# Re-pacing the prologue and first chunk: query-weight load in two column halves, x normalisation moved earlier, later GLU transposes, six early expert heads instead of seven, fewer side rows

A Trainium2 kernel in raw Bass, reviewed for correctness before it was run.

## The reference

~~~python
import jax, jax.numpy as jnp
from jax import lax
import numpy as np
D_MODEL = 1024
BATCH = 1
SEQ = 1024
DEPTH = 1
MIX_WIDTH = D_MODEL
ATTN_HEADS = 8
HEAD_DIM = 64
ATTN_WIDTH = ATTN_HEADS * HEAD_DIM
CONV_WIDTH = MIX_WIDTH - ATTN_WIDTH
CONV_KERNEL = 31
IN_COLS = 3 * ATTN_WIDTH + 2 * CONV_WIDTH
Q_BLOCK = 128
PEER_HEADS = 8
PEER_KEY_DIM = 128
PEER_HALF = PEER_KEY_DIM // 2
N_KEYS = 128
N_EXPERTS = N_KEYS * N_KEYS
PEER_TOPK = 16
PEER_CHUNK = 128
EPS = 1e-6
kernel_name = "hymba_sbattn_conformer_peer"
def rms_norm(x, g):
    xf = x.astype(jnp.float32)
    y = xf * lax.rsqrt(jnp.mean(xf * xf, axis=-1, keepdims=True) + EPS)
    return (y * g.astype(jnp.float32)).astype(x.dtype)
def layer_norm(x, g, b):
    xf = x.astype(jnp.float32)
    mu = jnp.mean(xf, axis=-1, keepdims=True)
    xc = xf - mu
    var = jnp.mean(xc * xc, axis=-1, keepdims=True)
    y = xc * lax.rsqrt(var + EPS) * g.astype(jnp.float32) + b.astype(jnp.float32)
    return y.astype(x.dtype)
def stick_breaking_attention(q, k, v):
    B, H, S, hd = q.shape
    qf, kf, vf = q.astype(jnp.float32), k.astype(jnp.float32), v.astype(jnp.float32)
    scale = hd ** -0.5
    key_pos = jnp.arange(S)
    n_blocks = S // Q_BLOCK
    def block(i):
        start = i * Q_BLOCK
        qb = lax.dynamic_slice_in_dim(qf, start, Q_BLOCK, axis=2)
        z = jnp.einsum('bhqd,bhkd->bhqk', qb, kf) * scale
        q_pos = start + jnp.arange(Q_BLOCK)
        mask = key_pos[None, :] < q_pos[:, None]
        log_keep = jnp.where(mask, jax.nn.log_sigmoid(-z), 0.0)
        later = lax.cumsum(log_keep, axis=3, reverse=True) - log_keep
        att = jnp.where(mask, jnp.exp(jax.nn.log_sigmoid(z) + later), 0.0)
        return jnp.einsum('bhqk,bhkd->bhqd', att, vf)
    out = lax.map(block, jnp.arange(n_blocks))
    out = out.transpose(1, 2, 0, 3, 4).reshape(B, H, S, hd)
    return out.astype(q.dtype)
def conformer_conv(u, conv_w, conv_b, ln_g, ln_b):
    a, gate = jnp.split(u, 2, axis=-1)
    h = a * jax.nn.sigmoid(gate)
    h = lax.conv_general_dilated(
        h, conv_w[:, None, :], window_strides=(1,),
        padding=[(CONV_KERNEL - 1, 0)],
        dimension_numbers=('NWC', 'WIO', 'NWC'),
        feature_group_count=CONV_WIDTH) + conv_b
    h = layer_norm(h, ln_g, ln_b)
    return jax.nn.silu(h)
def hybrid_mixer(x, norm_g, w_in, q_norm_g, k_norm_g, attn_out_g, conv_w, conv_b,
                 conv_ln_g, conv_ln_b, w_out):
    B, S, _ = x.shape
    xn = rms_norm(x, norm_g)
    proj = jnp.einsum('bsd,de->bse', xn, w_in)
    q, k, v, c = jnp.split(proj, [ATTN_WIDTH, 2 * ATTN_WIDTH, 3 * ATTN_WIDTH], axis=-1)
    q = rms_norm(q.reshape(B, S, ATTN_HEADS, HEAD_DIM), q_norm_g).transpose(0, 2, 1, 3)
    k = rms_norm(k.reshape(B, S, ATTN_HEADS, HEAD_DIM), k_norm_g).transpose(0, 2, 1, 3)
    v = v.reshape(B, S, ATTN_HEADS, HEAD_DIM).transpose(0, 2, 1, 3)
    o_attn = stick_breaking_attention(q, k, v).transpose(0, 2, 1, 3).reshape(B, S, ATTN_WIDTH)
    o_attn = rms_norm(o_attn, attn_out_g)
    o_conv = conformer_conv(c, conv_w, conv_b, conv_ln_g, conv_ln_b)
    mixed = jnp.concatenate([o_attn, o_conv], axis=-1)
    return x + jnp.einsum('bse,ed->bsd', mixed, w_out)
def peer_ffn(xn, wq, sub_k1, sub_k2, u_tab, v_tab):
    B, S, D = xn.shape
    xt = xn.reshape(-1, PEER_CHUNK, D)
    k1 = sub_k1.astype(jnp.float32)
    k2 = sub_k2.astype(jnp.float32)
    def chunk(xc):
        qh = jnp.einsum('cd,de->ce', xc, wq).reshape(-1, PEER_HEADS, PEER_KEY_DIM).astype(jnp.float32)
        s1 = jnp.einsum('chd,hnd->chn', qh[..., :PEER_HALF], k1)
        s2 = jnp.einsum('chd,hnd->chn', qh[..., PEER_HALF:], k2)
        v1, i1 = lax.top_k(s1, PEER_TOPK)
        v2, i2 = lax.top_k(s2, PEER_TOPK)
        cand = (v1[..., :, None] + v2[..., None, :]).reshape(-1, PEER_HEADS, PEER_TOPK * PEER_TOPK)
        cidx = (i1[..., :, None] * N_KEYS + i2[..., None, :]).reshape(-1, PEER_HEADS, PEER_TOPK * PEER_TOPK)
        top_s, pos = lax.top_k(cand, PEER_TOPK)
        experts = jnp.take_along_axis(cidx, pos, axis=-1)
        gates = jax.nn.softmax(top_s, axis=-1)
        u_sel = u_tab[experts]
        act = jax.nn.gelu(jnp.einsum('chkd,cd->chk', u_sel, xc).astype(jnp.float32), approximate=False)
        w = (gates * act).astype(xc.dtype)
        v_sel = v_tab[experts]
        return jnp.einsum('chk,chkd->cd', w, v_sel)
    y = lax.map(chunk, xt)
    return y.reshape(B, S, D)
def setup_inputs(seed: int = 0) -> dict:
    key = jax.random.key(seed)
    ks = jax.random.split(key, 16)
    f32 = jnp.float32
    n = lambda k, shape, s: (jax.random.normal(k, shape, f32) * s)
    gain = lambda k, shape: 1.0 + 0.01 * jax.random.normal(k, shape, f32)
    return {
        "x": jax.random.normal(ks[0], (BATCH, SEQ, D_MODEL), f32),
        "norm_mix_g": gain(ks[1], (DEPTH, D_MODEL)),
        "w_in": n(ks[2], (DEPTH, D_MODEL, IN_COLS), D_MODEL ** -0.5),
        "q_norm_g": gain(ks[3], (DEPTH, HEAD_DIM)),
        "k_norm_g": gain(ks[4], (DEPTH, HEAD_DIM)),
        "attn_out_g": gain(ks[5], (DEPTH, ATTN_WIDTH)),
        "conv_w": n(ks[6], (DEPTH, CONV_KERNEL, CONV_WIDTH), CONV_KERNEL ** -0.5),
        "conv_b": n(ks[7], (DEPTH, CONV_WIDTH), 0.01),
        "conv_ln_g": gain(ks[8], (DEPTH, CONV_WIDTH)),
        "conv_ln_b": n(ks[9], (DEPTH, CONV_WIDTH), 0.01),
        "w_out": n(ks[10], (DEPTH, MIX_WIDTH, D_MODEL), MIX_WIDTH ** -0.5),
        "norm_ffn_g": gain(ks[11], (DEPTH, D_MODEL)),
        "peer_wq": n(ks[12], (DEPTH, D_MODEL, PEER_HEADS * PEER_KEY_DIM), D_MODEL ** -0.5),
        "peer_k1": n(ks[13], (DEPTH, PEER_HEADS, N_KEYS, PEER_HALF), PEER_HALF ** -0.5),
        "peer_k2": n(ks[14], (DEPTH, PEER_HEADS, N_KEYS, PEER_HALF), PEER_HALF ** -0.5),
        "peer_u": n(jax.random.fold_in(ks[15], 0), (DEPTH, N_EXPERTS, D_MODEL), D_MODEL ** -0.5),
        "peer_v": n(jax.random.fold_in(ks[15], 1), (DEPTH, N_EXPERTS, D_MODEL), PEER_HEADS ** -0.5),
    }
def reference(x, norm_mix_g, w_in, q_norm_g, k_norm_g, attn_out_g, conv_w, conv_b,
              conv_ln_g, conv_ln_b, w_out, norm_ffn_g, peer_wq, peer_k1, peer_k2,
              peer_u, peer_v):
    h = x
    for l in range(DEPTH):
        h = hybrid_mixer(h, norm_mix_g[l], w_in[l], q_norm_g[l], k_norm_g[l], attn_out_g[l],
                         conv_w[l], conv_b[l], conv_ln_g[l], conv_ln_b[l], w_out[l])
        h = h + peer_ffn(rms_norm(h, norm_ffn_g[l]), peer_wq[l], peer_k1[l], peer_k2[l],
                         peer_u[l], peer_v[l])
    return h
_drawn_inputs = setup_inputs
def setup_inputs(seed=0):
    import zlib
    import numpy as np
    out = dict(_drawn_inputs(seed))
    spreads = {}
    factors = {'norm_mix_g': 3.718,
     'q_norm_g': 6.516,
     'k_norm_g': 7.229,
     'attn_out_g': 23.767,
     'conv_b': 13.901,
     'conv_ln_g': 33.823,
     'conv_ln_b': 34.447,
     'norm_ffn_g': 21.361}
    for name, (base, spread) in spreads.items():
        noise = np.random.default_rng([zlib.crc32(name.encode()), seed]).standard_normal(out[name].shape)
        drawn = base * np.exp(spread * noise) if base else spread * noise
        out[name] = __import__('jax').numpy.asarray(drawn.astype(out[name].dtype))
    for name, factor in factors.items():
        out[name] = (out[name] * factor).astype(out[name].dtype)
    return out
~~~

## The kernel before

This version passed the check below.

Parts that the change does not touch are left out, as marked.

~~~python
import numpy as np
import concourse.bass as bass
from concourse import mybir
F32 = mybir.dt.float32
BF16 = mybir.dt.bfloat16
I32 = mybir.dt.int32
U32 = mybir.dt.uint32
ALU = mybir.AluOpType
ACT = mybir.ActivationFunctionType
AXX = mybir.AxisListType.X
P = 128
SEQ, D = 1024, 1024
CHUNKS = SEQ // P
KT_D = D // P
HEADS, HD = 8, 64
AW = HEADS * HD
CW = D - AW
AB = AW // P
CB = CW // P
TAPS = 31
HALO = TAPS - 1
COLS = 3 * AW + 2 * CW
BANK = 512
PH, TOPK, NKEYS = 8, 16, 128
HALF = 64
ROWS = PH * TOPK
EPS = 1e-6
NEG = -1.0e30
LOWEST = -3.0e38
RING = {"u": 6, "v": 7}
EARLY = 7 * TOPK
EARLY_RING = 8
LAG = 20
SLOTS = ROWS
DIAGS = 8
SPREAD = TOPK + 1
ADD_H = (LAG + 4, LAG + 8)
FULL, STUB = 4, 4
WIDE = FULL * TOPK
CANDS = WIDE + (TOPK - FULL) * STUB
ATT0, ATT_STEP = 0, 5
ATT_SOFT, ATT_SUM, ATT_EXP = 2, 4, 5
ATT_T0, ATT_T1, ATT_USE = 6, 7, 8
ATT_END = ATT0 + ATT_STEP * (HEADS - 1) + ATT_USE
UNITS = 2 * HEADS
LEAD = 7
OWN_TAPS = 8
CONV_T, LN_STAT, LN_SCALE, CONV_BACK = (ATT_END + n for n in (-1, 0, 2, 3))
O_MEAN, O_NORM, O_T = (ATT_END + n for n in (1, 2, 3))
MIX, MIX_SLOTS = ATT_END + 6, 16
H_ADD, H_MEAN, H_NORM, H_T = (MIX + MIX_SLOTS + n for n in (0, 1, 3, 4))
QUERY, QUERY_SLOTS = H_T + 2, 18
QUERIED = (QUERY + QUERY_SLOTS // 2 + 1, QUERY + QUERY_SLOTS + 1)
SCORE = (QUERIED[0] + 1, QUERIED[0] + 2, QUERIED[1] + 1, QUERIED[1] + 2)
SEARCH = tuple(SCORE[1] + 1 + 2 * n for n in range(5)) + tuple(SCORE[3] + 1 + 2 * n for n in range(5))
CAND = SEARCH[-1] + 1
BEST = tuple(CAND + 3 + n for n in range(10))
SHIFT, SPLIT, LOOK = BEST[-1] + 1, BEST[-1] + 1, BEST[-1] + 2
LOOKS = 8
EXPERTS = LOOK + LOOKS
GATES = EXPERTS + 1
FRONT_SLOTS = GATES + 1
EARLY_TAPS = range(TAPS - OWN_TAPS)
TAP_SLOTS = ([ATT_END + 5 + n * (SEARCH[0] - ATT_END - 5) // len(EARLY_TAPS) for n in EARLY_TAPS]
             + [ATT0 + ATT_SUM + 2 + ATT_STEP * n for n in range(OWN_TAPS)])
KEY_HALVES = 2 * PH
assert len(TAP_SLOTS) == TAPS and TAP_SLOTS[-1] < CONV_T and FRONT_SLOTS <= SLOTS
def spread(view, dims):
    return bass.AP(view.tensor, view.offset, [list(view.ap[0])] + [list(d) for d in dims])
def row_of(c, e):
    return ROWS * c + e
def hold(eng, sem, value, passed):
# ... lines 73 to 90 left out
def build(nc, x, norm_mix_g, w_in, q_norm_g, k_norm_g, attn_out_g, conv_w, conv_b, conv_ln_g,
          conv_ln_b, w_out, norm_ffn_g, peer_wq, peer_k1, peer_k2, peer_u, peer_v, out):
    keep = Map(nc, nc.sbuf_base)
    ident = keep.tile("ident", [P, P], F32)
    ident_b = keep.tile("ident_b", [P, P], BF16)
    mask = keep.tile("mask", [P, P], BF16)
    kT = keep.tile("kT", [P, AB, SEQ], F32)
    vals = keep.tile("vals", [P, CHUNKS, AW], F32)
    keys_T = keep.tile("keys_T", [P, PH, NKEYS], F32)
    NVEC = KT_D + 4 * CB + 2
    vec = keep.tile("vec", [P, NVEC], F32)
    counting = keep.tile("counting", [P, TOPK, PH], BF16)
    taps = keep.tile("taps", [P, CB, TAPS], F32)
    w_kept = keep.tile("w_kept", [P, KT_D, D], F32)
    actT = keep.tile("actT", [P, KT_D, P], F32)
    qT = keep.tile("qT", [P, AB, P], F32)
    conv_in = keep.tile("conv_in", [P, CB, HALO + P], F32)
    acc = keep.tile("acc", [P, CB, P], F32)
    h_res = keep.tile("h_res", [P, D], F32)
    g_ffn = keep.tile("g_ffn", [P, D], F32)
    hn_next = keep.tile("hn_next", [P, D], F32)
    stat = keep.tile("stat", [P, 8], F32)
    gate_sum = keep.tile("gate_sum", [P, 2, PH], F32)
    experts = [keep.tile(f"experts{n}", [P, ROWS], I32) for n in range(2)]
    gates = [keep.tile(f"gates{n}", [P, ROWS], F32) for n in range(2)]
    dots = keep.tile("dots", [P, ROWS], F32)
    late = Map(nc, keep.at)
    wo_sb = late.tile("wo_sb", [P, KT_D, D], F32)
    wq_sb = late.tile("wq_sb", [P, KT_D, D], F32)
    log_keep = [late.tile(f"log_keep{n}", [P, SEQ], F32) for n in range(2)]
    relu_z = [late.tile(f"relu_z{n}", [P, SEQ], F32) for n in range(2)]
    top_v = late.tile("top_v", [P, PH, 2, TOPK], F32)
    top_i = late.tile("top_i", [P, PH, 2, TOPK], U32)
    best_v = late.tile("best_v", [P, PH, TOPK], F32)
    best_i = late.tile("best_i", [P, PH, TOPK], U32)
# ... lines 126 to 132 left out
    qT_spill = nc.dram_tensor("qT_spill", [CHUNKS, P, AW], F32, kind="Internal").ap()
    hT_spill = nc.dram_tensor("hT_spill", [P, CB, HALO + SEQ], F32, kind="Internal").ap()
    psum = nc.alloc_psum_tensor("psum", [P, 8, BANK], F32)
    S = Shared()
# ... lines 137 to 151 left out
    S.row_in = {kind: [nc.alloc_semaphore(f"{kind}_in{n}") for n in range(RING[kind])] for kind in "uv"}
    S.early_in = [nc.alloc_semaphore(f"early_in{n}") for n in range(EARLY_RING)]
    S.dotted = nc.alloc_semaphore("dotted")
    W = Scratch(log_keep[1][:, :].rearrange("p (h t) -> p h t", t=P), log_keep[0][:, 0:PH * CANDS],
                [r[:, :] for r in relu_z], top_v, top_i, best_v, best_i)
    S.q_in = nc.alloc_semaphore("q_in")
    S.c_in = nc.alloc_semaphore("c_in")
    S.wo_loaded = nc.alloc_semaphore("wo_loaded")
    S.tapped = nc.alloc_semaphore("tapped")
    S.conv_T = nc.alloc_semaphore("conv_T")
    S.bn_done = nc.alloc_semaphore("bn_done")
    S.ln_done = nc.alloc_semaphore("ln_done")
    S.ln_eps = nc.alloc_semaphore("ln_eps")
    S.ln_rooted = nc.alloc_semaphore("ln_rooted")
    S.ln_recip = nc.alloc_semaphore("ln_recip")
    S.cn_done = nc.alloc_semaphore("cn_done")
    S.cT_ready = nc.alloc_semaphore("cT_ready")
    S.swished = nc.alloc_semaphore("swished")
    S.z_ready = nc.alloc_semaphore("z_ready")
    S.abs_done = nc.alloc_semaphore("abs_done")
    S.exp_done = nc.alloc_semaphore("exp_done")
    S.ln_done1 = nc.alloc_semaphore("ln_done1")
    S.relu_done = nc.alloc_semaphore("relu_done")
    S.summed = nc.alloc_semaphore("summed")
    S.stick = nc.alloc_semaphore("stick")
    S.att_done = nc.alloc_semaphore("att_done")
    S.att_T = nc.alloc_semaphore("att_T")
    S.att_copied = nc.alloc_semaphore("att_copied")
    S.attended = nc.alloc_semaphore("attended")
    S.o_squared = nc.alloc_semaphore("o_squared")
    S.o_meaned = nc.alloc_semaphore("o_meaned")
    S.o_rooted = nc.alloc_semaphore("o_rooted")
    S.o_recip = nc.alloc_semaphore("o_recip")
    S.o_normed = nc.alloc_semaphore("o_normed")
    S.o_T = nc.alloc_semaphore("o_T")
    S.o_copied = nc.alloc_semaphore("o_copied")
    S.wq_loaded = nc.alloc_semaphore("wq_loaded")
    S.g_loaded = nc.alloc_semaphore("g_loaded")
    S.x_in = nc.alloc_semaphore("x_in")
    S.mixed = nc.alloc_semaphore("mixed")
    S.h_done = nc.alloc_semaphore("h_done")
    S.h_squared = nc.alloc_semaphore("h_squared")
    S.h_meaned = nc.alloc_semaphore("h_meaned")
    S.h_rooted = nc.alloc_semaphore("h_rooted")
    S.h_recip = nc.alloc_semaphore("h_recip")
    S.h_normed = nc.alloc_semaphore("h_normed")
    S.h_T = nc.alloc_semaphore("h_T")
    S.h_copied = nc.alloc_semaphore("h_copied")
    S.queried = nc.alloc_semaphore("queried")
    S.queries_copied = nc.alloc_semaphore("queries_copied")
    S.scored = nc.alloc_semaphore("scored")
    S.top8 = nc.alloc_semaphore("top8")
    S.index8 = nc.alloc_semaphore("index8")
    S.replaced = nc.alloc_semaphore("replaced")
    S.top16 = nc.alloc_semaphore("top16")
    S.index16 = nc.alloc_semaphore("index16")
    S.top_floated = nc.alloc_semaphore("top_floated")
    S.cand_done = nc.alloc_semaphore("cand_done")
    S.best8 = nc.alloc_semaphore("best8")
    S.bindex8 = nc.alloc_semaphore("bindex8")
    S.breplaced = nc.alloc_semaphore("breplaced")
    S.best16 = nc.alloc_semaphore("best16")
    S.bindex16 = nc.alloc_semaphore("bindex16")
    S.split = nc.alloc_semaphore("split")
    S.split_i = nc.alloc_semaphore("split_i")
    S.split_t = nc.alloc_semaphore("split_t")
    S.split_j = nc.alloc_semaphore("split_j")
    S.matched = nc.alloc_semaphore("matched")
    S.picked = nc.alloc_semaphore("picked")
    S.folded = nc.alloc_semaphore("folded")
    S.looked = nc.alloc_semaphore("looked")
    S.experts_done = nc.alloc_semaphore("experts_done")
    S.g_shifted = nc.alloc_semaphore("g_shifted")
    S.g_exped = nc.alloc_semaphore("g_exped")
    S.g_summed = nc.alloc_semaphore("g_summed")
    S.g_recip = nc.alloc_semaphore("g_recip")
    S.gates_done = nc.alloc_semaphore("gates_done")
    S.taken = nc.alloc_semaphore("taken")
    S.row_added = nc.alloc_semaphore("row_added")
    S.weighted = nc.alloc_semaphore("weighted")
    S.dve_passed = nc.alloc_semaphore("dve_passed")
# ... lines 233 to 240 left out
def phase0(block, nc, S, base, psum, ident, ident_b, mask, kT, vals, keys_T, w_kept, wo_sb, wq_sb, actT, qT,
# ... lines 242 to 245 left out
    GROUPS = COLS // BANK
    Q, K, V, A, G = range(GROUPS)
    ORDER = (A, G, Q, K, V)
    w_sb = m.tile("w_sb", [P, GROUPS, KT_D, BANK], F32)
    x_in = m.tile("x_in", [P, D], F32)
    xn = m.tile("xn", [P, D], F32)
    xnT = m.tile("xnT", [P, KT_D, P], F32)
    squares = m.tile("squares", [P, 2 * AW], F32)
    qn, kn = squares[:, 0:AW], squares[:, AW:]
    qT_out = m.tile("qT_out", [P, AW], F32)
    sig = m.tile("sig", [P, CW], F32)
    glu = m.tile("glu", [P, CW], F32)
    hT_out = m.tile("hT_out", [P, CB, P], F32)
    rows = m.tile("rows", [P, P], F32)
    taps_turn = Map(nc, m.at)
    taps_row = m.tile("taps_row", [TAPS, CW], F32)
    keys = S.g_ffn[:, :].rearrange("p (h a d) -> p h a d", h=PH, a=2)
    x_stat = m.tile("x_stat", [P, 4], F32)
    qk_stat = m.tile("qk_stat", [P, 4, 2 * HEADS], F32)
    soft = S.hn_next
    relu_attT = S.h_res
    bn = m.tile("first_bn", [P, 6], F32)
    ln_stat = m.tile("first_ln_stat", [P, 8], F32)
    spare = vals[:, CHUNKS - 2:, :].rearrange("p c n -> p (c n)")
    wide = m.tile("first_wide", [P, SEQ], F32)[:, :]
    W = Scratch(spare.rearrange("p (h t) -> p h t", t=P), spare[:, 0:PH * CANDS], [wide, wide],
                taps_turn.tile("first_top_v", [P, PH, 2, TOPK], F32), taps_turn.tile("first_top_i", [P, PH, 2, TOPK], U32),
                m.tile("first_best_v", [P, PH, TOPK], F32), m.tile("first_best_i", [P, PH, TOPK], U32))
    assert m.at <= nc.sbuf_usable_end
    NVEC = vec.shape[1]
    ps = [psum[:, b, :] for b in (0, 1, 4, 4, 1)]
    z_ps = psum[:, 2:4, :].rearrange("p b n -> p (b n)")
    X, Y = psum[:, 2, :], psum[:, 3, :]
# ... lines 279 to 298 left out
    NSMALL = 8
    LAST = CHUNKS - 1
# ... lines 301 to 306 left out
    def _(sp):
# ... lines 308 to 342 left out
        store_h(0)
        sp.dma_start(w_kept[:, :, :], w_out[0].rearrange("(k p) n -> p k n", p=P)).then_inc(S.wo_loaded, 16)
        next_x(1)
        store_q(0)
# ... lines 347 to 351 left out
        sp.dma_start(S.h_res[:, :], x[0, 0:P, :]).then_inc(S.x_in, 16)
        sp.wait_ge(S.tapped, TAPS * CB)
        sp.wait_ge(hT_stored, 32)
        sp.dma_start(conv_in[:, :, :], hT_spill[:, :, P:2 * P + HALO]).then_inc(S.c_in, 16)
        store_q(1)
        sp.wait_ge(qT_stored, 32)
        sp.dma_start(qT[:, :, :].rearrange("p b t -> p (b t)"), qT_spill[1]).then_inc(S.q_in, 16)
        sp.wait_ge(S.mixed, 1)
        sp.dma_start(w_kept[:, :, :], peer_wq[0].rearrange("(k p) n -> p k n", p=P)).then_inc(S.wq_loaded, 16)
        for i in range(2, CHUNKS):
            store_h(i)
            if i < LAST - 1:
                next_x(i + 1)
            if i == LAST:
                sp.wait_ge(projected[G], CHUNKS)
                sp.dma_start(wo_sb[:, :, :], w_out[0].rearrange("(k p) n -> p k n", p=P)).then_inc(S.wo_loaded, 16)
            store_q(i)
        sp.wait_ge(projected[K], CHUNKS)
        sp.dma_start(wq_sb[:, :, :], peer_wq[0].rearrange("(k p) n -> p k n", p=P)).then_inc(S.wq_loaded, 16)
        sp.wait_ge(qT_stored, 16 * CHUNKS)
        sp.wait_ge(hT_stored, 16 * CHUNKS)
# ... lines 373 to 396 left out
    def _(pe):
# ... lines 398 to 410 left out
        def transpose_x(i):
# ... lines 412 to 414 left out
            for k in range(KT_D):
                last = nc.tensor.transpose((tA, tB)[k // 4][:, (k % 4) * P:(k % 4 + 1) * P],
                                           xn[:, k * P:(k + 1) * P], ident[:, :])
                if k % 4 == 3:
                    last.then_inc(xT_ready, 1)
        def project(i, g, half=None):
            if i == 0 and half != 1:
                pe.wait_ge(w_loaded[g], 16)
# ... lines 423 to 478 left out
        def first_transpose_conv():
            pe.wait_ge(S.tapped, TAPS * CB)
            pe.wait_ge(keys_copied, 2)
            for c in range(CB):
                last = nc.tensor.transpose(X[:, c * P:(c + 1) * P], acc[:, c, :], ident[:, :])
            last.then_inc(S.conv_T, 1)
# ... lines 485 to 490 left out
        def first_transpose_conv_back():
            pe.wait_ge(S.cn_done, 1)
            for c in range(CB):
                last = nc.tensor.transpose(tC[:, c * P:(c + 1) * P], cn[:, c * P:(c + 1) * P], ident[:, :])
            last.then_inc(S.cT_ready, 1)
        mix, transpose_h, query, score_keys = tensor_front(nc, pe, S, W, (z_ps, z_ps), w_kept, w_kept)
        def chunk(i, after_g=None, after_q=None, after_k=None, inside_v=None):
            project(i, A)
            project(i, G)
            if after_g:
                after_g()
            project(i, Q, 0)
            transpose_glu(i)
            project(i, Q, 1)
            if after_q:
                after_q()
            project(i, K)
            if after_k:
                after_k()
            if i < LAST:
                transpose_x(i + 1)
            project(i, V, 0)
            if inside_v:
                inside_v()
            project(i, V, 1)
        def attend_first():
            first_attend()
            transpose_keys()
        def turn_back():
            first_transpose_o()
            first_transpose_conv()
# ... lines 522 to 535 left out
        for n in range(MIX_SLOTS):
            mix(0, n)
        project(2, A)
        transpose_h(0)
        project(2, G, 0)
        query_first()
        project(2, G, 1)
        project(2, Q, 0)
        score_first()
        pe.wait_ge(S.swished, CB)
        transpose_glu(2)
        project(2, Q, 1)
        project(2, K)
        transpose_x(3)
        project(2, V)
        transpose_qk(2)
        for i in range(3, CHUNKS):
            chunk(i)
            transpose_qk(i)
    @block.scalar
    def _(act):
        def square_x(i):
            act.wait_ge(x_loaded, 16 * (i + 1))
            if not isinstance(i, int) or i:
                act.wait_ge(xT_ready, 2 * i)
                act.wait_ge(x_meaned, i)
            nc.scalar.activation(xn[:, :], x_in[:, :], ACT.Square, accum_out=x_stat[:, 0:1]).then_inc(x_squared, 1)
        def root_x(i):
            act.wait_ge(x_meaned, i + 1)
            if not isinstance(i, int) or i:
# ... lines 566 to 576 left out
        def square_qk(i, parts=(Q, K)):
            for g in parts:
# ... lines 579 to 582 left out
                nc.scalar.activation(squares[:, n * AW:(n + 1) * AW], ps[g], ACT.Square).then_inc(qk_squared, 1)
        def gate(i):
            act.wait_ge(projected[G], i + 1)
            if not isinstance(i, int) or i:
# ... lines 587 to 600 left out
        def copy_qk(i):
# ... lines 602 to 609 left out
            nc.scalar.activation(kT[:, :, bass.ds(i * P, P)], ps[K].rearrange("p (b t) -> p b t", b=AB),
                                 ACT.Copy, scale=g_k).then_inc(kT_copied, 1)
        def copy_glu(i):
            act.wait_ge(hT_ready, i + 1)
            if not isinstance(i, int) or i:
# ... lines 615 to 651 left out
        def first_swish():
            act.wait_ge(S.cT_ready, 1)
            for c in range(CB):
                nc.scalar.activation(actT[:, AB + c, :], tC[:, c * P:(c + 1) * P], ACT.Silu,
                                     bias=b_ln[:, c:c + 1], scale=g_ln[:, c:c + 1]).then_inc(S.swished, 1)
        square_h, root_h, copy_h, copy_queries, exp_gates = scalar_front(nc, act, S, W, (z_ps, z_ps))
        def chunk(i):
            gate(i)
            copy_glu(i)
            if i < LAST:
                square_x(i + 1)
                root_x(i + 1)
            square_qk(i)
            root_qk(i)
            if i == 0:
                copy_qk(0)
            copy_v(i)
            if i < LAST:
                copy_xT(i + 1)
            if i:
                copy_qk(i)
        nc.scalar.preload_act_table(ACT.Sqrt)
        square_x(0)
        root_x(0)
        copy_xT(0)
        chunk(0)
        first_soften()
        first_weigh()
        gate(1)
        first_copy_weights()
        copy_glu(1)
        square_x(2)
        root_x(2)
        square_qk(1, (Q,))
        first_rms()
        square_qk(1, (K,))
        first_copy_o()
        first_root_ln()
        root_qk(1)
        first_swish()
        copy_v(1)
        copy_xT(2)
        copy_qk(1)
        square_h(0)
        root_h(0)
        copy_h(0)
        copy_queries(0, 0)
        copy_queries(0, 1)
        for i in range(2, CHUNKS):
            chunk(i)
            if i == 4:
                exp_gates(0)
    @block.vector
    def _(dve):
        def norm_x(i):
            dve.wait_ge(x_squared, i + 1)
            if not isinstance(i, int) or i:
# ... lines 709 to 729 left out
        def scale_qk(i):
# ... lines 731 to 735 left out
            for n, (g, to, done, used) in enumerate(((Q, qn, q_normed, qT_ready), (K, kn, k_normed, kT_ready))):
                if not isinstance(i, int) or i:
                    dve.wait_ge(used, i)
                nc.vector.tensor_tensor(to[:, :].rearrange("p (h d) -> p h d", d=HD),
                                        ps[g].rearrange("p (h d) -> p h d", d=HD),
                                        spread(qk_stat[:, 3, n * HEADS:], [[1, HEADS], [0, HD]]),
                                        ALU.mult).then_inc(done, 1)
        def glu_(i):
            dve.wait_ge(gated, i + 1)
            dve.wait_ge(projected[A], i + 1)
# ... lines 746 to 764 left out
        def first_convolve(f, t):
# ... lines 766 to 771 left out
            else:
                dve.wait_ge(S.tapped, (TAPS * f + t) * CB)
            for c in range(CB):
                if t == 0:
                    nc.vector.tensor_scalar(acc[:, c, :], conv_in[:, c, 0:P], taps[:, c, 0:1],
                                            b_conv[:, c:c + 1], ALU.mult, ALU.add).then_inc(S.tapped, 1)
                else:
                    nc.vector.scalar_tensor_tensor(out=acc[:, c, :], in0=conv_in[:, c, t:t + P],
                                                   scalar=taps[:, c, t:t + 1], in1=acc[:, c, :],
                                                   op0=ALU.mult, op1=ALU.add).then_inc(S.tapped, 1)
        def convolve_first(f, lo, hi):
            for t in range(lo, hi):
                first_convolve(f, t)
# ... lines 785 to 798 left out
        def hn_go_live():
            dve.wait_ge(S.h_normed, 1)
            nc.vector.tensor_copy(hn, S.hn_next[:, :]).then_inc(S.taken, 1)
        def dot_early(lo, hi):
            for e in range(lo, hi):
                if e == 0:
                    dve.wait_ge(S.taken, 1)
                dve.wait_ge(S.early_in[e % EARLY_RING], 16 * (e // EARLY_RING + 1))
                row = w_kept[:, e % EARLY_RING, :]
                nc.vector.tensor_tensor_reduce(out=row, in0=row, in1=hn, scale=1.0, scalar=0.0,
                                               op0=ALU.mult, op1=ALU.add,
                                               accum_out=S.dots[:, e:e + 1]).then_inc(S.dotted, 1)
        norm_x(0)
        dve.wait_ge(setup_T, 1)
        nc.vector.tensor_copy(vec[:, :], tC[:, 0:NVEC]).then_inc(setup_copied, 1)
        nc.vector.tensor_copy(taps[:, :, :], tC[:, P:P + CB * 32].rearrange("p (c t) -> p c t", t=32)[:, :, 0:TAPS]).then_inc(setup_copied, 1)
        glu_(0)
        norm_x(1)
        convolve_first(0, 0, 7)
        norm_qk(0)
        scale_qk(0)
        convolve_first(0, 7, 17)
        first_accumulate()
        convolve_first(0, 17, 21)
        glu_(1)
        norm_x(2)
        convolve_first(0, 21, 26)
        first_norm_o()
        dve.wait_ge(keys_turned, 1)
        for t, bank in enumerate((X, Y)):
            nc.vector.tensor_copy(keys_T[:, 4 * t:4 * t + 4, :],
                                  bank.rearrange("p (h n) -> p h n", n=NKEYS)).then_inc(keys_copied, 1)
        convolve_first(0, 26, TAPS)
        first_ln()
        norm_qk(1)
        scale_qk(1)
        convolve_first(1, 0, 10)
        add_residual(0)
        mean_h(0)
        norm_h(0)
        convolve_first(1, 10, 25)
        for stage in range(5):
            search_keys(0, 2 * stage)
        glu_(2)
        norm_x(3)
        for stage in range(5):
            search_keys(0, 2 * stage + 1)
        norm_qk(2)
        scale_qk(2)
        for n in range(3):
            add_candidates(0, n)
        for n in range(10):
            search_candidates(0, n)
        shift_gates(0)
        glu_(3)
        norm_x(4)
        split_positions(0)
        for n in range(LOOKS):
            look_up(0, n)
        number_experts(0)
        hn_go_live()
        norm_qk(3)
        scale_qk(3)
        convolve_first(1, 25, TAPS)
        for i, lo in zip(range(4, CHUNKS), range(0, EARLY, 28)):
            dot_early(lo, lo + 10)
            glu_(i)
            if i < LAST:
                norm_x(i + 1)
            dot_early(lo + 10, lo + 20)
            norm_qk(i)
            scale_qk(i)
            dot_early(lo + 20, lo + 28)
            if i == 5:
                finish_gates(0)
def tensor_front(nc, pe, S, W, z, wo_sb, wq_sb):
    def mix(f, n):
        if n == 0:
            pe.wait_ge(S.stick, UNITS * (f + 1))
            pe.wait_ge(S.o_copied, AB * (f + 1))
            pe.wait_ge(S.swished, CB * (f + 1))
            pe.wait_ge(S.wo_loaded, 32 if later(f) else 16)
        total = 2 * KT_D
        for m in range(total * n // MIX_SLOTS, total * (n + 1) // MIX_SLOTS):
            j, k = m // KT_D, m % KT_D
            product = nc.tensor.matmul(z[0][:, j * BANK:(j + 1) * BANK], S.actT[:, k, :],
                                       wo_sb[:, k, j * BANK:(j + 1) * BANK], start=k == 0, stop=k == KT_D - 1)
            if m == total - 1:
                product.then_inc(S.mixed, 1)
    def transpose_h(f):
# ... lines 889 to 891 left out
            if k % 4 == 3:
                last.then_inc(S.h_T, 1)
    def query(f, n):
        if n == 0:
            pe.wait_ge(S.h_copied, 2 * (f + 1))
            pe.wait_ge(S.h_done, f + 1)
            pe.wait_ge(S.wq_loaded, 32 if later(f) else 16)
        total = PH * KT_D
        for m in range(total * n // QUERY_SLOTS, total * (n + 1) // QUERY_SLOTS):
            h, k = m // KT_D, m % KT_D
            product = nc.tensor.matmul(z[0][:, h * P:(h + 1) * P], wq_sb[:, k, h * P:(h + 1) * P],
                                       S.actT[:, k, :], start=k == 0, stop=k == KT_D - 1)
            if m in (total // 2 - 1, total - 1):
                product.then_inc(S.queried, 1)
    def score_keys(f, pair):
        bank = z[1 - pair // 2]
        if pair < 2 and z[0] is not z[1]:
# ... lines 909 to 914 left out
        for h in (2 * pair, 2 * pair + 1):
            for half in range(2):
                at, rows = half * BANK + h % 4 * NKEYS, slice(half * HALF, (half + 1) * HALF)
                last = nc.tensor.matmul(bank[:, at:at + NKEYS], W.queries[rows, h, :], S.keys_T[rows, h, :],
                                        start=True, stop=True)
        last.then_inc(S.scored, 1)
# ... lines 921 to 950 left out
def vector_front(nc, dve, S, W, z, rows_through):
# ... lines 952 to 1009 left out
    BY_RANK = [[PH, TOPK], [1, PH]]
    OF_HEADS = [[1, TOPK], [TOPK, PH]]
# ... lines 1012 to 1046 left out
    def shift_gates(f):
# ... lines 1048 to 1050 left out
        nc.vector.tensor_tensor(S.gates[f % 2][:, :].rearrange("p (h k) -> p h k", k=TOPK), W.best_v[:, :, :],
                                spread(W.best_v[:, 0, 0:1], [[TOPK, PH], [0, TOPK]]), ALU.subtract).then_inc(S.g_shifted, 1)
    def split_positions(f):
        dve.wait_ge(S.bindex16, PH * (f + 1))
        pos = W.best_i[:, :, :].rearrange("p h k -> p (h k)")
# ... lines 1056 to 1071 left out
    EVERY_SOURCE = [[ROWS, TOPK], [PH, TOPK], [1, PH]]
    OF_SOURCE = [[PH, TOPK], [0, TOPK], [1, PH]]
# ... lines 1074 to 1129 left out
def phase1(block, nc, S, W, base, psum, ident, ident_b, mask, kT, vals, keys_T, w_kept, wo_sb, wq_sb, actT, qT,
# ... lines 1131 to 1133 left out
    ring_v = m.tile("ring_v", [P, RING["v"] - 1, D], F32)
    slots = {"u": [w_kept[:, n, :] for n in range(RING["u"])],
             "v": [ring_v[:, n, :] for n in range(RING["v"] - 1)] + [w_kept[:, KT_D - 1, :]]}
    diag = m.tile("diag", [P, DIAGS, P], F32)
    small = Map(nc, m.at)
    bn = small.tile("bn", [P, 6], F32)
    ln_stat = small.tile("ln_stat", [P, 8], F32)
    dots = S.dots
    geld = small.tile("geld", [P, ROWS], F32)
    weights = small.tile("weights", [P, ROWS], F32)
# ... lines 1144 to 1155 left out
    TAP_OPS = TAPS * CB
# ... lines 1157 to 1159 left out
    weighted, row_added = S.weighted, S.row_added
    pool_passed = sem("pool_passed")
    side_added = sem("side_added")
    FIRST, TAIL = 0, CHUNKS - 1
    CAUGHT = ROWS - LAG
    first_at = {4 + e * (SLOTS - 5) // CAUGHT: e for e in range(CAUGHT)}
    SIDE = ([row_of(FIRST, e) for e in range(CAUGHT) if e % 5 in (1, 3)]
            + [row_of(TAIL, e) for e in range(ROWS - LAG, ROWS) if e % 4 == 3])
    FIRST_SIDES = len([n for n in SIDE if n < ROWS])
    y_side = w_kept[:, KT_D - 2, :]
    in_side = lambda c, e: row_of(c, e) in SIDE
    def pe_rows(n):
        return n + 1 - len([t for t in SIDE if t <= n])
    def slot(kind, n):
        return slots[kind][n % RING[kind]]
    def landed(kind, n):
        earlier = EARLY if kind == "u" else 0
        return row_in[kind][n % RING[kind]], 16 * ((n - earlier) // RING[kind] + 1)
    def slot_before(kind, n):
        before = n - RING[kind]
        if kind == "u" and before < EARLY:
            return max(e for e in range(EARLY) if e % EARLY_RING == n % RING["u"])
        return before
    def u_at(c, s):
        if c != FIRST:
            return s
        e = EARLY + s // 2
        return e if s % 2 == 0 and e < ROWS else None
    def v_at(c, s):
        if c == FIRST:
            return (FIRST, first_at[s]) if s in first_at else None
        return (c, s - LAG) if s >= LAG else (c - 1, s - LAG + ROWS)
    def diagonal_at(c, s):
        if c == FIRST and s < SLOTS - LAG + SPREAD:
            return (FIRST, first_at[s + LAG - SPREAD]) if s + LAG - SPREAD in first_at else None
        return (c, s - SPREAD) if s >= SPREAD else (c - 1, s - SPREAD + ROWS)
    def heads_ended(c, s):
        if c == FIRST:
            h = EARLY // TOPK + s // (2 * TOPK) - 1
            return [h] if s and s % (2 * TOPK) == 0 and h < PH - 1 else []
        return [s // TOPK - 1] if s and s % TOPK == 0 else []
    def units_of(f):
        keys = (f + 1) * P
        return ((0, BANK, keys), (1, 0, BANK)) if keys > BANK else ((1, 0, keys),)
    def bounds(f, u):
        return {n: (lo, hi) for n, lo, hi in units_of(f)}[u]
    def z_of(f, a, u):
        lo, hi = bounds(f, u)
        return z_bank[u if f >= 4 else a % 2][:, 0:hi - lo]
    def counts(f):
        return 1 if f >= 4 else 2
# ... lines 1211 to 1274 left out
    def _(pe):
# ... lines 1276 to 1334 left out
        def add_h(c, j):
            pe.wait_ge(S.h_done, c + 1)
            nc.tensor.matmul(y_ps[:, j * BANK:(j + 1) * BANK], ident[:, :],
                             S.h_res[:, j * BANK:(j + 1) * BANK], start=False, stop=False).then_inc(h_added, 1)
        def add_row(c, e):
            n = row_of(c, e)
# ... lines 1341 to 1399 left out
    def _(act):
# ... lines 1401 to 1456 left out
        def swish(f):
# ... lines 1458 to 1460 left out
            for c in range(CB):
                nc.scalar.activation(actT[:, AB + c, :], z_bank[1][:, c * P:(c + 1) * P], ACT.Silu,
                                     bias=b_ln[:, c:c + 1], scale=g_ln[:, c:c + 1]).then_inc(S.swished, 1)
        def gelu(c, w):
            act.wait_ge(dotted, ROWS * c + TOPK * (w + 1))
# ... lines 1466 to 1476 left out
        def copy_y(c):
            act.wait_ge(S.taken, c + 2)
            for j in range(2):
# ... lines 1480 to 1482 left out
                else:
                    act.wait_ge(row_added, pe_rows(ROWS * (c + 1) - 1))
                nc.scalar.activation(y_out[:, at], y_ps[:, at], ACT.Copy).then_inc(y_copied, 1)
        def front(f, s):
            two = f >= 4
# ... lines 1488 to 1524 left out
        def step(c, f):
            for s in range(SLOTS):
                if c is not None:
                    if s == 0 and later(c):
                        gelu(c - 1, PH - 1)
                    for w in heads_ended(c, s):
                        gelu(c, w)
                    if s == LAG and c > FIRST + 1:
                        copy_y(c - 1)
                    d = diagonal_at(c, s)
                    if d is not None and not in_side(*d):
                        spread_weight(*d)
                attends = f is not None and later(f) and s % TOPK == 0 and s + LEAD < ATT_END
                attends_next = f is not None and f + 1 < CHUNKS and s == SLOTS - LEAD + 1
                if attends or attends_next:
                    nc.scalar.preload_act_table_set("natural_log_exp_and_others")
                front_slot(f, s)
        for h in range(EARLY // TOPK):
            gelu(FIRST, h)
        over_chunks(step)
        gelu(CHUNKS - 1, PH - 1)
        for e in range(ROWS - SPREAD, ROWS):
            if not in_side(TAIL, e):
                spread_weight(TAIL, e)
    @block.vector
    def _(dve):
        (add_residual, mean_h, norm_h, search_keys, add_candidates, search_candidates, shift_gates,
         split_positions, look_up, number_experts, finish_gates) = vector_front(nc, dve, S, W, (z_ps, w_ps), pe_rows)
        def accumulate(f, a, u):
            lo, hi = bounds(f, u)
            l, r, done = S.log_keep[a % 2], S.relu_z[a % 2], UNITS * f + 2 * a + u + 1
            dve.wait_ge(S.ln_done1, done)
            dve.wait_ge(S.relu_done, done)
            back = slice(hi - 1, lo - 1 if lo else None, -1)
            carry = 0.0
            if u and f >= 4:
# ... lines 1561 to 1563 left out
            dve.wait_ge(S.summed, done)
            nc.vector.tensor_tensor(r[:, lo:hi], z_of(f, a, u), l[:, lo:hi], ALU.subtract).then_inc(S.stick, counts(f))
        def mean_o(f):
            dve.wait_ge(S.o_squared, f + 1)
# ... lines 1568 to 1577 left out
        def convolve(f, t):
# ... lines 1579 to 1582 left out
            else:
                dve.wait_ge(S.tapped, TAP_OPS * f + t * CB)
            for c in range(CB):
                if t == 0:
# ... lines 1587 to 1631 left out
        def weigh_rows(c, h):
# ... lines 1633 to 1635 left out
            if later(c):
                dve.wait_ge(diagonal, pe_rows(row_of(c - 1, (h + 1) * TOPK) - 1))
            at = slice(h * TOPK, (h + 1) * TOPK)
            nc.vector.tensor_tensor(weights[:, at], geld[:, at], S.gates[c % 2][:, at], ALU.mult).then_inc(weighted, 1)
        def add_row_aside(n):
            at = SIDE[n]
            e, row = at % ROWS, slot("v", at)
            dve.wait_ge(*landed("v", at))
            if n:
                dve.wait_ge(side_added, n)
# ... lines 1646 to 1650 left out
        def end_first_y():
            dve.wait_ge(S.taken, FIRST + 2)
            dve.wait_ge(side_added, FIRST_SIDES)
            for j in range(2):
                at = slice(j * BANK, (j + 1) * BANK)
                if j == 0:
                    dve.wait_ge(half_added, FIRST + 1)
                else:
                    dve.wait_ge(row_added, pe_rows(ROWS - 1))
                nc.vector.tensor_tensor(y_out[:, at], y_ps[:, at], y_side[:, at], ALU.add).then_inc(y_copied, 1)
        def end_y():
            dve.wait_ge(row_added, pe_rows(CHUNKS * ROWS - 1))
            dve.wait_ge(side_added, len(SIDE))
            dve.wait_ge(y_stored, 16 * (CHUNKS - 1))
            nc.vector.tensor_tensor(y_out[:, :], y_ps, y_side, ALU.add).then_inc(y_copied, 2)
# ... lines 1666 to 1720 left out
        def step(c, f):
            if c is not None and later(c):
                hn_go_live(c)
            for s in range(SLOTS):
                if c is not None:
# ... lines 1726 to 1730 left out
                    if s:
                        for h in heads_ended(c, s - 1):
                            weigh_rows(c, h)
                    if c == FIRST and v is not None and in_side(*v):
                        add_row_aside(SIDE.index(row_of(*v)))
                    if c == FIRST + 1 and s == LAG:
                        end_first_y()
                front_slot(f, s)
        for h in range(EARLY // TOPK):
            weigh_rows(FIRST, h)
        over_chunks(step)
        weigh_rows(CHUNKS - 1, PH - 1)
        for n in range(FIRST_SIDES, len(SIDE)):
            add_row_aside(n)
        end_y()
_INS = ["x", "norm_mix_g", "w_in", "q_norm_g", "k_norm_g", "attn_out_g", "conv_w", "conv_b", "conv_ln_g",
        "conv_ln_b", "w_out", "norm_ffn_g", "peer_wq", "peer_k1", "peer_k2", "peer_u", "peer_v"]
def kernel(**inputs):
    import concourse.bacc as _bacc
# ... lines 1750 to 1752 left out
    for name in _INS:
        a = np.ascontiguousarray(inputs[name])
        arrays[f"in_{name}"] = a
        args.append(nc.dram_tensor(f"in_{name}", a.shape, mybir.dt.from_np(a.dtype), kind="ExternalInput").ap())
    args.append(nc.dram_tensor("out_0", [1, SEQ, D], F32, kind="ExternalOutput").ap())
# ... lines 1758 to 1761 left out
~~~

## The change

The change shortens the prologue and balances the engines around it. The query weights arrive as two column halves so that the first four heads' queries can start before the whole matrix has landed. The x normalisation of later chunks runs earlier, and GLU transposes from chunk 2 on sit inside the V projection. One early head's dot products move from the prologue into the first main chunk, and DVE takes fewer rows aside there.

~~~diff
--- before.py
+++ after.py
@@ -27,9 +27,10 @@
 EPS = 1e-6
 NEG = -1.0e30
 LOWEST = -3.0e38
 RING = {"u": 6, "v": 7}
-EARLY = 7 * TOPK
+EARLY = 6 * TOPK
+AHEAD = EARLY // TOPK - 1
 EARLY_RING = 8
 LAG = 20
 SLOTS = ROWS
 DIAGS = 8
@@ -356,9 +357,11 @@
         store_q(1)
         sp.wait_ge(qT_stored, 32)
         sp.dma_start(qT[:, :, :].rearrange("p b t -> p (b t)"), qT_spill[1]).then_inc(S.q_in, 16)
         sp.wait_ge(S.mixed, 1)
-        sp.dma_start(w_kept[:, :, :], peer_wq[0].rearrange("(k p) n -> p k n", p=P)).then_inc(S.wq_loaded, 16)
+        for n in range(2):
+            at = slice(n * BANK, (n + 1) * BANK)
+            sp.dma_start(w_kept[:, :, at], peer_wq[0, :, at].rearrange("(k p) n -> p k n", p=P)).then_inc(S.wq_loaded, 16)
         for i in range(2, CHUNKS):
             store_h(i)
             if i < LAST - 1:
                 next_x(i + 1)
@@ -499,9 +502,10 @@
             project(i, G)
             if after_g:
                 after_g()
             project(i, Q, 0)
-            transpose_glu(i)
+            if i < 2:
+                transpose_glu(i)
             project(i, Q, 1)
             if after_q:
                 after_q()
             project(i, K)
@@ -511,8 +515,10 @@
                 transpose_x(i + 1)
             project(i, V, 0)
             if inside_v:
                 inside_v()
+            if i > 1:
+                transpose_glu(i)
             project(i, V, 1)
         def attend_first():
             first_attend()
             transpose_keys()
@@ -541,14 +547,15 @@
         query_first()
         project(2, G, 1)
         project(2, Q, 0)
         score_first()
-        pe.wait_ge(S.swished, CB)
-        transpose_glu(2)
         project(2, Q, 1)
         project(2, K)
         transpose_x(3)
-        project(2, V)
+        project(2, V, 0)
+        pe.wait_ge(S.swished, CB)
+        transpose_glu(2)
+        project(2, V, 1)
         transpose_qk(2)
         for i in range(3, CHUNKS):
             chunk(i)
             transpose_qk(i)
@@ -655,17 +662,22 @@
                 nc.scalar.activation(actT[:, AB + c, :], tC[:, c * P:(c + 1) * P], ACT.Silu,
                                      bias=b_ln[:, c:c + 1], scale=g_ln[:, c:c + 1]).then_inc(S.swished, 1)
         square_h, root_h, copy_h, copy_queries, exp_gates = scalar_front(nc, act, S, W, (z_ps, z_ps))
         def chunk(i):
-            gate(i)
-            copy_glu(i)
-            if i < LAST:
+            if 3 <= i < LAST:
                 square_x(i + 1)
                 root_x(i + 1)
+            gate(i)
+            if i == 0:
+                copy_glu(0)
+                square_x(1)
+                root_x(1)
             square_qk(i)
             root_qk(i)
             if i == 0:
                 copy_qk(0)
+            else:
+                copy_glu(i)
             copy_v(i)
             if i < LAST:
                 copy_xT(i + 1)
             if i:
@@ -675,14 +687,14 @@
         root_x(0)
         copy_xT(0)
         chunk(0)
         first_soften()
+        square_x(2)
+        root_x(2)
         first_weigh()
         gate(1)
         first_copy_weights()
         copy_glu(1)
-        square_x(2)
-        root_x(2)
         square_qk(1, (Q,))
         first_rms()
         square_qk(1, (K,))
         first_copy_o()
@@ -693,8 +705,10 @@
         copy_xT(2)
         copy_qk(1)
         square_h(0)
         root_h(0)
+        square_x(3)
+        root_x(3)
         copy_h(0)
         copy_queries(0, 0)
         copy_queries(0, 1)
         for i in range(2, CHUNKS):
@@ -818,60 +832,62 @@
         norm_qk(0)
         scale_qk(0)
         convolve_first(0, 7, 17)
         first_accumulate()
+        norm_x(2)
         convolve_first(0, 17, 21)
         glu_(1)
-        norm_x(2)
-        convolve_first(0, 21, 26)
+        convolve_first(0, 21, 27)
         first_norm_o()
         dve.wait_ge(keys_turned, 1)
         for t, bank in enumerate((X, Y)):
             nc.vector.tensor_copy(keys_T[:, 4 * t:4 * t + 4, :],
                                   bank.rearrange("p (h n) -> p h n", n=NKEYS)).then_inc(keys_copied, 1)
-        convolve_first(0, 26, TAPS)
+        convolve_first(0, 27, TAPS)
         first_ln()
         norm_qk(1)
         scale_qk(1)
-        convolve_first(1, 0, 10)
+        convolve_first(1, 0, 12)
         add_residual(0)
         mean_h(0)
         norm_h(0)
-        convolve_first(1, 10, 25)
+        norm_x(3)
+        convolve_first(1, 12, 28)
         for stage in range(5):
             search_keys(0, 2 * stage)
         glu_(2)
-        norm_x(3)
         for stage in range(5):
             search_keys(0, 2 * stage + 1)
         norm_qk(2)
         scale_qk(2)
         for n in range(3):
             add_candidates(0, n)
+        norm_x(4)
         for n in range(10):
             search_candidates(0, n)
         shift_gates(0)
+        split_positions(0)
         glu_(3)
-        norm_x(4)
-        split_positions(0)
         for n in range(LOOKS):
             look_up(0, n)
         number_experts(0)
         hn_go_live()
         norm_qk(3)
         scale_qk(3)
-        convolve_first(1, 25, TAPS)
-        for i, lo in zip(range(4, CHUNKS), range(0, EARLY, 28)):
-            dot_early(lo, lo + 10)
-            glu_(i)
+        convolve_first(1, 28, TAPS)
+        for i, lo in zip(range(4, CHUNKS), range(0, EARLY, 22)):
+            dot_early(lo, lo + 5)
             if i < LAST:
                 norm_x(i + 1)
-            dot_early(lo + 10, lo + 20)
+            dot_early(lo + 5, lo + 12)
+            glu_(i)
+            dot_early(lo + 12, lo + 21)
             norm_qk(i)
             scale_qk(i)
-            dot_early(lo + 20, lo + 28)
+            dot_early(lo + 21, lo + 22)
             if i == 5:
                 finish_gates(0)
+        dot_early(4 * 22, EARLY)
 def tensor_front(nc, pe, S, W, z, wo_sb, wq_sb):
     def mix(f, n):
         if n == 0:
             pe.wait_ge(S.stick, UNITS * (f + 1))
@@ -894,12 +910,14 @@
     def query(f, n):
         if n == 0:
             pe.wait_ge(S.h_copied, 2 * (f + 1))
             pe.wait_ge(S.h_done, f + 1)
-            pe.wait_ge(S.wq_loaded, 32 if later(f) else 16)
+            pe.wait_ge(S.wq_loaded, 48 if later(f) else 16)
         total = PH * KT_D
         for m in range(total * n // QUERY_SLOTS, total * (n + 1) // QUERY_SLOTS):
             h, k = m // KT_D, m % KT_D
+            if f == 0 and m == total // 2:
+                pe.wait_ge(S.wq_loaded, 32)
             product = nc.tensor.matmul(z[0][:, h * P:(h + 1) * P], wq_sb[:, k, h * P:(h + 1) * P],
                                        S.actT[:, k, :], start=k == 0, stop=k == KT_D - 1)
             if m in (total // 2 - 1, total - 1):
                 product.then_inc(S.queried, 1)
@@ -1162,9 +1180,9 @@
     side_added = sem("side_added")
     FIRST, TAIL = 0, CHUNKS - 1
     CAUGHT = ROWS - LAG
     first_at = {4 + e * (SLOTS - 5) // CAUGHT: e for e in range(CAUGHT)}
-    SIDE = ([row_of(FIRST, e) for e in range(CAUGHT) if e % 5 in (1, 3)]
+    SIDE = ([row_of(FIRST, e) for e in range(CAUGHT) if e % 3 == 2]
             + [row_of(TAIL, e) for e in range(ROWS - LAG, ROWS) if e % 4 == 3])
     FIRST_SIDES = len([n for n in SIDE if n < ROWS])
     y_side = w_kept[:, KT_D - 2, :]
     in_side = lambda c, e: row_of(c, e) in SIDE
@@ -1194,10 +1212,10 @@
             return (FIRST, first_at[s + LAG - SPREAD]) if s + LAG - SPREAD in first_at else None
         return (c, s - SPREAD) if s >= SPREAD else (c - 1, s - SPREAD + ROWS)
     def heads_ended(c, s):
         if c == FIRST:
-            h = EARLY // TOPK + s // (2 * TOPK) - 1
-            return [h] if s and s % (2 * TOPK) == 0 and h < PH - 1 else []
+            h = AHEAD + s // (2 * TOPK)
+            return [h] if s % (2 * TOPK) == 0 and h < PH - 1 else []
         return [s // TOPK - 1] if s and s % TOPK == 0 else []
     def units_of(f):
         keys = (f + 1) * P
         return ((0, BANK, keys), (1, 0, BANK)) if keys > BANK else ((1, 0, keys),)
@@ -1538,9 +1556,9 @@
                 attends_next = f is not None and f + 1 < CHUNKS and s == SLOTS - LEAD + 1
                 if attends or attends_next:
                     nc.scalar.preload_act_table_set("natural_log_exp_and_others")
                 front_slot(f, s)
-        for h in range(EARLY // TOPK):
+        for h in range(AHEAD):
             gelu(FIRST, h)
         over_chunks(step)
         gelu(CHUNKS - 1, PH - 1)
         for e in range(ROWS - SPREAD, ROWS):
@@ -1735,9 +1753,9 @@
                         add_row_aside(SIDE.index(row_of(*v)))
                     if c == FIRST + 1 and s == LAG:
                         end_first_y()
                 front_slot(f, s)
-        for h in range(EARLY // TOPK):
+        for h in range(AHEAD):
             weigh_rows(FIRST, h)
         over_chunks(step)
         weigh_rows(CHUNKS - 1, PH - 1)
         for n in range(FIRST_SIDES, len(SIDE)):
~~~

## The check

The check is the build for the chip, then a run in the instruction-level simulator with its race detector on. The run must end, and the outputs must be finite and agree with the reference within bounds. The ways it can end:

A. it passes
B. a data race: two accesses to the same memory (SBUF, PSUM or DRAM) that nothing orders, a PSUM bank conflict among them
C. a semaphore race: a wait that different increments can meet, or an increment or clear that is not ordered with a wait and can change what the wait sees
D. deadlock or hang: instructions wait on each other for ever, whether the build finds the cycle, the simulator stops, or the run times out
E. NaN or inf turns up in an output or on the way
F. wrong values: finite, but they differ from the reference by more than the check allows
G. a read of memory that was never written or still holds another tile's data, or an access out of bounds
H. the build refuses the kernel: no space, an operand or instruction that the hardware rules do not allow, or a check of the builder such as low-precision accumulation
I. the chip stops the program with an error

## The review, before the run

**Query-weight load (least trusted).** SP now issues two DMAs back to back into `w_kept[:, :, at]`. Both carry `.then_inc(S.wq_loaded, 16)`, and SP waits on nothing between them. PE enters `query(0, 0)` with `pe.wait_ge(S.wq_loaded, 16)` and reads columns 0..511. It waits for 32 only at `m == total // 2`.

The wait for 32 is sound, because 32 is everything issued so far. The wait for 48 in later chunks is also sound, at 16 + 16 + 16. The wait for 16 is not tied to the first half.

The Trainium skill's page "DMA: Bandwidth & Descriptors" says that a DMA's 16 increments come from engines that finish independently. It adds that DMAs on one queue are not ordered in completion, and that in-flight transfers need a semaphore each. A count of 16 can therefore be all of the second half, or a mixture of both. Heads 0..3 would then read `w_kept[:, k, 0:512]` while the first DMA may still be writing it.

The earlier code avoids this pattern wherever it is visible. `w_loaded[g]` is one semaphore per group, and `row_in` and `early_in` are one per slot. The old `wq_loaded` had its second load behind `projected[K]`, long after PE had passed 16. Here nothing PE does after its wait for 16 orders the second increment.

**x normalisation.** Chunk 7 must be loaded although the last call is `next_x(6)`, so `next_x(i)` must load chunk i+1.
- `square_x(3)` needs `next_x(2)`, `transpose_x(2)` (in `chunk(1)`) and the mean of chunk 2. All precede it.
- `square_x(4)` needs `next_x(3)`, which SP issues after `store_h(2)`, so after `copy_glu(2)` in ACT's previous chunk.
- DVE's `norm_x(4)` follows `scale_qk(2)`, so ACT can finish `copy_qk(2)` and reach `square_x(4)`. No cycle.
- `norm_x(2)` follows `first_accumulate` on DVE. ACT runs `root_x(2)` between `first_soften` and `first_weigh`, so neither engine waits on a later item of the other.

**GLU transposes.** For i ≥ 2, V half 0 comes first. It shares bank 4 with A, so it already needs `glu_(i)`. The transposes go to `tC`, not to V's bank, so V's accumulation stays intact. ACT places `copy_glu(i)` after `root_qk(i)` and before `copy_v(i)`, matching PE's order. The `S.swished` guard moved together with `transpose_glu(2)`.

**Convolution counts.** Chunk 0 runs 0–17, 17–21, 21–27, 27–31. Chunk 1 runs 0–12, 12–28, 28–31. Every tap occurs once, in order.

**Early dots.** `zip(range(4, CHUNKS), range(0, EARLY, 22))` gives lo = 0, 22, 44, 66. These cover 0..87, and the tail call covers 88..95, making 96. Rows 96..127 fall at s = 0, 2, …, 62.

Ring slots for n = 96..101 are 0..5. `slot_before` gives 88..93, and `landed` starts at 16 for each slot. All are consistent.

**Heads.** Five are weighted ahead. Head 5 is gelu'd at s = 0 and weighted at s = 1. Head 6 is gelu'd at s = 32, after row 111's dot at s = 30. Head 7 is left to the next chunk. Diagonals for row 81 or 96 come far later, so the weights exist.

**Side rows.** `e % 3 == 2` below 108 gives 36 rows, and row 0 stays on PE to start the accumulation. The first aside write to `w_kept[:, 6, :]` is at s = 6. By then DVE has waited for head 5, hence for all 96 early dots. `pe_rows` and `FIRST_SIDES` derive from the list. The v slot in `w_kept[:, 7, :]` relies on a wait in lines not shown.

**Layout and numerics.** The halves are [128, 8, 512] on both sides of each DMA. No arithmetic formula changes apart from which engine adds some rows. Nothing is read unwritten.

Only the intermediate `wq_loaded` wait stays open. It would pass if the detector treated one queue's DMAs as completing in order. It could instead be reported as a memory race on `w_kept`.

A 17%, B 9%, C 66%, D 4%, E 0.5%, F 2%, G 0.5%, H 0.5%, I 0.5%.

Forecast: C

## The result

The version failed with a semaphore race.

~~~text
SemaphoreRace: PE (I-879) waits for semaphore $153 wq_loaded >= 16, which can be met by SP (I-148) (incremented it to 16) and also by SP (I-149) (incremented it to 32): on hardware the wait may pass after either.
~~~

## The repair

A later version passed the same check. Against the failing version:

~~~diff
--- before.py
+++ after.py
@@ -181,18 +181,19 @@
     S.attended = nc.alloc_semaphore("attended")
     S.o_squared = nc.alloc_semaphore("o_squared")
     S.o_meaned = nc.alloc_semaphore("o_meaned")
     S.o_rooted = nc.alloc_semaphore("o_rooted")
     S.o_recip = nc.alloc_semaphore("o_recip")
     S.o_normed = nc.alloc_semaphore("o_normed")
     S.o_T = nc.alloc_semaphore("o_T")
     S.o_copied = nc.alloc_semaphore("o_copied")
     S.wq_loaded = nc.alloc_semaphore("wq_loaded")
+    S.wq_first = nc.alloc_semaphore("wq_first")
     S.g_loaded = nc.alloc_semaphore("g_loaded")
     S.x_in = nc.alloc_semaphore("x_in")
     S.mixed = nc.alloc_semaphore("mixed")
     S.h_done = nc.alloc_semaphore("h_done")
     S.h_squared = nc.alloc_semaphore("h_squared")
     S.h_meaned = nc.alloc_semaphore("h_meaned")
     S.h_rooted = nc.alloc_semaphore("h_rooted")
     S.h_recip = nc.alloc_semaphore("h_recip")
     S.h_normed = nc.alloc_semaphore("h_normed")
@@ -352,21 +353,21 @@
         sp.wait_ge(S.attended, HEADS)
         sp.dma_start(S.h_res[:, :], x[0, 0:P, :]).then_inc(S.x_in, 16)
         sp.wait_ge(S.tapped, TAPS * CB)
         sp.wait_ge(hT_stored, 32)
         sp.dma_start(conv_in[:, :, :], hT_spill[:, :, P:2 * P + HALO]).then_inc(S.c_in, 16)
         store_q(1)
         sp.wait_ge(qT_stored, 32)
         sp.dma_start(qT[:, :, :].rearrange("p b t -> p (b t)"), qT_spill[1]).then_inc(S.q_in, 16)
         sp.wait_ge(S.mixed, 1)
-        for n in range(2):
+        for n, landed in enumerate((S.wq_first, S.wq_loaded)):
             at = slice(n * BANK, (n + 1) * BANK)
-            sp.dma_start(w_kept[:, :, at], peer_wq[0, :, at].rearrange("(k p) n -> p k n", p=P)).then_inc(S.wq_loaded, 16)
+            sp.dma_start(w_kept[:, :, at], peer_wq[0, :, at].rearrange("(k p) n -> p k n", p=P)).then_inc(landed, 16)
         for i in range(2, CHUNKS):
             store_h(i)
             if i < LAST - 1:
                 next_x(i + 1)
             if i == LAST:
                 sp.wait_ge(projected[G], CHUNKS)
                 sp.dma_start(wo_sb[:, :, :], w_out[0].rearrange("(k p) n -> p k n", p=P)).then_inc(S.wo_loaded, 16)
             store_q(i)
         sp.wait_ge(projected[K], CHUNKS)
@@ -905,24 +906,27 @@
         pe.wait_ge(S.h_normed, f + 1)
         for k in range(KT_D):
             last = nc.tensor.transpose(z[1][:, k * P:(k + 1) * P], S.hn_next[:, k * P:(k + 1) * P], S.ident[:, :])
             if k % 4 == 3:
                 last.then_inc(S.h_T, 1)
     def query(f, n):
         if n == 0:
             pe.wait_ge(S.h_copied, 2 * (f + 1))
             pe.wait_ge(S.h_done, f + 1)
-            pe.wait_ge(S.wq_loaded, 48 if later(f) else 16)
+            if later(f):
+                pe.wait_ge(S.wq_loaded, 32)
+            else:
+                pe.wait_ge(S.wq_first, 16)
         total = PH * KT_D
         for m in range(total * n // QUERY_SLOTS, total * (n + 1) // QUERY_SLOTS):
             h, k = m // KT_D, m % KT_D
             if f == 0 and m == total // 2:
-                pe.wait_ge(S.wq_loaded, 32)
+                pe.wait_ge(S.wq_loaded, 16)
             product = nc.tensor.matmul(z[0][:, h * P:(h + 1) * P], wq_sb[:, k, h * P:(h + 1) * P],
                                        S.actT[:, k, :], start=k == 0, stop=k == KT_D - 1)
             if m in (total // 2 - 1, total - 1):
                 product.then_inc(S.queried, 1)
     def score_keys(f, pair):
         bank = z[1 - pair // 2]
         if pair < 2 and z[0] is not z[1]:
             pe.wait_ge(S.queries_copied, 2 * f + 1)
         else:
~~~

## Which parts matter

Each of these was run through the same check:

- only the part of the repair at lines 190 to 190 (from `S.g_loaded = nc.alloc_semaphore("g_loaded")`) of the failing version: failed with a semaphore race, as before
- only the part of the repair at lines 919 to 919 (from `pe.wait_ge(S.wq_loaded, 32)`) of the failing version: failed with a semaphore race, as before
- the repair without its part at lines 361 to 363 (from `for n in range(2):`) of the failing version: deadlocked ("DeadlockException: Deadlock detected! / simulate(): machine quiescent with 42 timeline(s) still parked — deadlock: /   core 0 I-151: parked on SemWait { wait: SyncWait { sync_type: semaphore, id: 234, ant_name: Some("hT_copied"), wait_mode: sem_ge_imm, wait_value: Some(3), wait_reg: None }, receive_overhead_ns: 0 }")
- the repair without its part at lines 914 to 914 (from `pe.wait_ge(S.wq_loaded, 48 if later(f) else 16)`) of the failing version: deadlocked ("DeadlockException: Deadlock detected! / simulate(): machine quiescent with 18 timeline(s) still parked — deadlock: /   core 0 I-12891: parked on DeviceAcquire { device: Engine { engine: PE, component: WAIT_STAGE }, role: OTHER, parts: DeviceParts { mask: 65535, mode: 0 } }")
- the repair without its part at lines 919 to 919 (from `pe.wait_ge(S.wq_loaded, 32)`) of the failing version: deadlocked ("DeadlockException: Deadlock detected! / simulate(): machine quiescent with 41 timeline(s) still parked — deadlock: /   core 0 I-151: parked on SemWait { wait: SyncWait { sync_type: semaphore, id: 234, ant_name: Some("hT_copied"), wait_mode: sem_ge_imm, wait_value: Some(3), wait_reg: None }, receive_overhead_ns: 0 }")

## Why

**The fault.** SP issues both halves of the query weights in one loop, with no wait between them:

`for n in range(2):` … `sp.dma_start(w_kept[:, :, at], …).then_inc(S.wq_loaded, 16)`

Both DMAs raise `S.wq_loaded`. PE starts `query(0, 0)` behind `pe.wait_ge(S.wq_loaded, 48 if later(f) else 16)`, so for chunk 0 it waits for 16. Heads 0 to 3 then read columns 0..511, which the n = 0 DMA writes.

Nothing ties the first 16 counts to that DMA. The second increment does not depend on PE having passed its wait, because SP issues the second DMA without waiting for anything after the first. In chunk 0, PE's next wait on this semaphore is at `m == total // 2` (m = 32, head 4).

**The message.** `wq_loaded` is raised three times in all: by n = 0 (to 16), by n = 1 (to 32) and by the later `wq_sb` load (to 48). The tool names the first two, I-148 and I-149. The wait for 16 occurs only at the start of chunk 0's query, so it is I-879. Either increment can meet that wait. The waits for 32 and 48 are not named. Each asks for everything that can have been issued by then.

**The repair.** It has four parts, and they work as one:
- `S.wq_first = nc.alloc_semaphore("wq_first")` makes the name. Alone it leaves the race as before.
- `for n, landed in enumerate((S.wq_first, S.wq_loaded)):` gives each half its own semaphore. This removes the shared count.
- `pe.wait_ge(S.wq_first, 16)` for chunk 0, and `wq_loaded` at 32 for later chunks, moves PE's first wait to the first half. It also lowers the later target from 48, since `wq_loaded` now totals 32.
- `pe.wait_ge(S.wq_loaded, 16)` at `m == total // 2` waits for the second half. Alone it leaves the race as before.

This cures the fault. `wq_first` has one increment, so 16 means that the first half has landed. `wq_loaded` reaches 16 through the second half only. Its next increment sits behind `sp.wait_ge(projected[K], CHUNKS)`, and PE makes the last K projection after chunk 0's queries.

**What the part runs show.** Leaving out any of the last three parts deadlocks.
- Without the SP part, nobody raises `wq_first`, and PE stops at the start of chunk 0's query.
- Without the part at 919, the old wait for 32 stays, and PE stops at m = 32, wanting 32 when only 16 can have come.
- In both of these, PE's order is `query_first()`, then `transpose_glu(2)`. SP's order is the two halves, then `store_h(2)`, then the `wq_sb` load. The reported wait for `hT_copied` at 3 fits `store_h(2)`, which needs ACT's `copy_glu(2)` and so PE's `transpose_glu(2)`. SP therefore waits for PE. In the second case PE also waits for SP's later load. The lines of `store_h` are left out, so the owner of I-151 is inferred.
- Without the part at 914, a later chunk wants 48 while the total is 32. The parked PE wait stage fits that, but the message does not name the semaphore.

The other edits (normalisation order, GLU transposes, early heads, side rows) are unchanged in the repaired version, which passed. They have nothing to do with this failure.

**Not settled.** Whether the simulator's run would also have read wrong bytes is not shown, nor is any separate memory race on `w_kept`. One DMA for the whole matrix, with the waits put back as before the change, would also remove the shared count; not run with the rest of the change.

## On a chip

Yes, it could do harm: the Trainium skill's page "DMA: Bandwidth & Descriptors" says that two DMAs in flight on one semaphore can pass a wait before the first has fully landed, and reports stale data on trn2 in such a case. Here heads 0 to 3 of chunk 0 could multiply by `w_out` bytes still in `w_kept` and pick wrong experts with no error raised. How often the timing would allow it is not shown.

## The review in hindsight

The forecast and the cause were both right. The deciding step was to ask which increment can meet each threshold, rather than only whether the totals add up: "The wait for 16 is not tied to the first half." The review separated this wait from those for 32 and 48, which it called sound because each asks for everything issued by then.

The comparison with the old code also held. There the second `wq_loaded` increment stood behind `projected[K]`, after PE had passed 16; in the new loop both increments are issued back to back.

Its closures of the other areas (`square_x` order, `transpose_glu` placement, early dots, heads, side rows) agree with the repaired version, which keeps all of them and passed. The 9% left on a memory race was a fair hedge, since the same missing order leaves the bytes of `w_kept` unprotected as well. No real flaw shows.

## What to carry to other kernels

When one DMA is split into pieces so that a consumer can start early, check that each intermediate wait can be met by one set of increments only. Two pieces in flight on one semaphore make the lower threshold ambiguous, even on one queue; give each piece its own semaphore, or wait for the full total, and check that no other increment of that semaphore can meet the wait in place of a counted one. When the increments are moved, recount every wait on the old semaphore, in the same trip and in later ones: in the runs above, a single target left at its old value turned the race into a deadlock.
